# A change to a kernel

A Trainium2 kernel in Tile. Each change is traced through the code before it is run; then its result is given, and at the end why.

## The inputs

From the reference program:

~~~python
D_MODEL = 1024
BATCH = 1
SEQ = 1024
DEPTH = 1
CHUNK = 64
Q_BLOCK = 128
NORM_EPS = 1e-6
MLA_HEADS = 8
MLA_Q_RANK = 384
MLA_KV_RANK = 256
MLA_NOPE = 64
MLA_ROPE = 32
MLA_QK_DIM = MLA_NOPE + MLA_ROPE
MLA_V = 64
ROPE_THETA = 10000.0
FOX_HEADS = 8
FOX_HEAD_DIM = 64
FOX_WIDTH = FOX_HEADS * FOX_HEAD_DIM
SSM_HEADS = 16
SSM_HEAD_DIM = 64
SSM_INNER = SSM_HEADS * SSM_HEAD_DIM
SSM_GROUPS = 2
SSM_STATE = 128
SSM_CONV = 4
SSM_XBC = SSM_INNER + 2 * SSM_GROUPS * SSM_STATE
D_FF = 2816
FFN_CONV = 3
N_BRANCH = 3
MLA_OUT = MLA_HEADS * MLA_V
MLA_IN = MLA_Q_RANK + MLA_KV_RANK + MLA_ROPE
FOX_IN = 3 * FOX_WIDTH + FOX_HEADS
SSM_IN = SSM_INNER + SSM_XBC + SSM_HEADS
GATE_IN = N_BRANCH * D_MODEL
D_IN = MLA_IN + FOX_IN + SSM_IN + GATE_IN
kernel_name = "hybrid_mla_fox_ssd_gated_block"
~~~

The reference program's inputs, by name, type and shape:

~~~text
x: float32 [1, 1024, 1024]
positions: int32 [1, 1024]
norm_mix_g: float32 [1, 1024]
w_in: float32 [1, 1024, 7864]
b_gate: float32 [1, 3072]
mla_q_norm_g: float32 [1, 384]
mla_w_uq: float32 [1, 384, 768]
mla_kv_norm_g: float32 [1, 256]
mla_w_ukv: float32 [1, 256, 1024]
mla_q_gain: float32 [1, 96]
mla_k_gain: float32 [1, 96]
fox_q_gain: float32 [1, 64]
fox_k_gain: float32 [1, 64]
fox_b_f: float32 [1, 8]
ssm_conv_w: float32 [1, 4, 1536]
ssm_conv_b: float32 [1, 1536]
ssm_dt_bias: float32 [1, 16]
ssm_A_log: float32 [1, 16]
ssm_D: float32 [1, 16]
ssm_norm_g: float32 [1, 1024]
w_br_mla: float32 [1, 512, 1024]
w_br_fox: float32 [1, 512, 1024]
w_br_ssm: float32 [1, 1024, 1024]
w_out: float32 [1, 1024, 1024]
norm_ffn_g: float32 [1, 1024]
ffn_w_up: float32 [1, 1024, 5632]
ffn_conv_w: float32 [1, 3, 5632]
ffn_conv_b: float32 [1, 5632]
ffn_w_down: float32 [1, 2816, 1024]
~~~

## The kernel

This version passes the check below. Parts that the changes do not touch are left out, as marked.

~~~python
import math
from contextlib import ExitStack
import numpy as np
import concourse.bass as bass
import concourse.tile as tile
from concourse import mybir
from concourse.masks import make_identity
from concourse._compat import with_exitstack
F32 = mybir.dt.float32
F32R = mybir.dt.float32r
BF16 = mybir.dt.bfloat16
I32 = mybir.dt.int32
# ... lines 13 to 15 left out
PSUM = bass.MemoryType.PSUM
DRAM = bass.MemoryType.DRAM
P = 128
D = 1024
S = 1024
NT = S // P
NK = D // P
# ... lines 23 to 29 left out
NFH = NFF // 2
def f32(ap):
    return ap.bitcast(F32)
@with_exitstack
def block_kernel(ctx: ExitStack, tc: tile.TileContext, x, positions, norm_mix_g, w_in, b_gate,
# ... lines 35 to 39 left out
    V, A, G, T, SY = nc.vector, nc.scalar, nc.gpsimd, nc.tensor, nc.sync
    def TP(name, bufs, **kw):
        if kw.get("space") != DRAM:
            kw["reuse_waits"] = "tile"
        return tc.tile_pool(name=name, bufs=bufs, **kw)
# ... lines 45 to 53 left out
    def scratch(shape, name, dt=F32):
        return dp.tile(shape, dt, name=name, tag=name)
# ... lines 56 to 62 left out
    g_d = [scratch([NK, P, S], f"g_d{b}") for b in range(3)]
    att_d = [scratch([512, S], f"att_d{b}") for b in range(2)]
    cum_d = scratch([2, P, P], "cum_d")
    ys_d = scratch([NK, P, S], "ys_d")
# ... lines 67 to 80 left out
    G.affine_select(out=tri, in_=ones, compare_op=ALU.is_ge, fill=0.0, base=0,
                    pattern=[[1, P]], channel_multiplier=-1)
    strict = const([P, P], F32, "strict")
    G.affine_select(out=strict, in_=ones, compare_op=ALU.is_gt, fill=0.0, base=0,
                    pattern=[[-1, P]], channel_multiplier=1)
    mssd = const([P, 4, P], BF16, "mssd")
    G.memset(mssd, 0.0)
    G.affine_select(out=mssd, in_=mssd, compare_op=ALU.is_ge, fill=NEG, base=0,
                    pattern=[[0, 4], [1, P]], channel_multiplier=-1)
    mfox = const([P, P], BF16, "mfox")
    G.memset(mfox, 0.0)
    G.affine_select(out=mfox, in_=mfox, compare_op=ALU.is_ge, fill=NEG, base=0,
                    pattern=[[-1, P]], channel_multiplier=1)
# ... lines 94 to 96 left out
    def bcast(src, n, name, pool=None):
# ... lines 98 to 103 left out
    pc_n = const([P, NK], F32, "pc_n")
# ... lines 105 to 109 left out
    def uid(s):
        cnt[0] += 1
        return f"{s}_{cnt[0]}"
    def split(h, l, src, he=None, le=None):
        he = he or A
        le = le or V
        i = A.activation(h, src, AF.Copy) if he is A else he.tensor_copy(h, src)
        return i, le.tensor_sub(l, src, f32(h))
    def rsqrt(pool, y, v, n):
        yi = pool.tile([P, n], I32, name=uid("rs_i"), tag="rs_i")
        V.tensor_single_scalar(yi, v.bitcast(I32), 1, op=ALU.logical_shift_right)
# ... lines 121 to 123 left out
        for _ in range(3):
# ... lines 125 to 131 left out
    def mm3(ps, lh, ll, rh, rl, nk):
        n = 3 * nk
        i = 0
        for k in range(nk):
            for a, b in ((lh, rh), (lh, rl), (ll, rh)):
                T.matmul(ps, a(k), b(k), start=(i == 0), stop=(i == n - 1))
                i += 1
# ... lines 139 to 142 left out
    def norm_tile(pool, tag, spool, psp, xt, gbc, h, l, t, ptag):
# ... lines 144 to 149 left out
        A.activation(xn, xt, AF.Square, accum_out=ss)
# ... lines 151 to 158 left out
        half, c0 = t // 4, (t % 4) * P
        for g in range(2):
            pt = psp.tile([P, 4, P], F32, name=uid("pt"), tag=ptag, bufs=2)
# ... lines 162 to 164 left out
            hs = h[half][:, 4 * g:4 * g + 4, c0:c0 + P]
# ... lines 166 to 169 left out
    def tok(hl, t):
        half, c0 = t // 4, (t % 4) * P
# ... lines 172 to 175 left out
    psp = pjp.enter_context(TP("psb", 1, space=PSUM))
    def acc(name="acc", tag="mm"):
        return psp.tile([P, 512], F32, name=uid(name), tag=tag, bufs=4 if tag == "mm" else 2)
    def tps(shape=None):
        return psp.tile(shape or [P, 4, P], F32, name=uid("tp"), tag="tp", bufs=2)
# ... lines 181 to 234 left out
        V.scalar_tensor_tensor(out=ra, in0=rc, scalar=-1.0, in1=rc, op0=ALU.mult, op1=ALU.max)
# ... lines 236 to 238 left out
        A.activation(cos, ra, AF.Sin, bias=hpi, scale=-1.0)
# ... lines 240 to 244 left out
        pt = psp.tile([P, 84], F32, name="pcp", tag="tp", bufs=2)
        T.transpose(pt, pr, ident[0:84, 0:84])
        A.activation(pc_g, pt, AF.Copy, scale=0.5)
# ... lines 248 to 257 left out
        pt = psp.tile([P, NK], F32, name="pcn", tag="tp", bufs=2)
        T.transpose(pt, pr, ident[0:NK, 0:NK])
        A.activation(pc_n, pt, AF.Copy)
        for col, src, sc in ((gq_col, mla_q_gain, 96.0 ** -0.5), (gk_col, mla_k_gain, 1.0)):
# ... lines 262 to 265 left out
        for col, src, sc in ((fq_col, fox_q_gain, 0.125), (fk_col, fox_k_gain, 1.0)):
# ... lines 267 to 292 left out
                raw = mp.tile([P, 1, 512], F32, name=uid("raw"), tag="raw", bufs=3)[:, 0, :]
# ... lines 294 to 303 left out
        def load_cols(k0, k1, c0=0, c1=672):
# ... lines 305 to 307 left out
                raw = mp.tile([P, 1, 672], F32, name=uid("raw"), tag="sq", bufs=1)
            else:
                raw = mp.tile([P, 1, 512], F32, name=uid("raw"), tag="raw", bufs=3)[:, :, 0:c1 - c0]
# ... lines 311 to 383 left out
            raw = fvp.tile([P, 2, 256], F32, name=uid("raw"), tag="vr", bufs=2)
# ... lines 385 to 397 left out
                raw = zrp.tile([P, 2, 512], F32, name=uid("raw"), tag="zr", bufs=4)
            else:
                raw = f32(fpl.tile([P, 2, 512], F32R, name=uid("raw"), tag=("wh", "wl")[k // 2 % 2]))
            SY.dma_start(raw, w_inv[:, k:k + 2, c0:c0 + 512])
            raws.append((k, raw))
    def heads_turn(t, qn, kn):
        for src, col, dsts in ((qn, gq_col, (q_h, q_l)), (kn, gk_col, (k_h, k_l))):
            for g in range(2):
# ... lines 406 to 409 left out
                sl = mp.tile([96, 4, P], F32R, name=uid("sl"), tag="sl")
# ... lines 411 to 415 left out
    with ExitStack() as pm:
# ... lines 417 to 431 left out
        for t in range(NT):
# ... lines 433 to 443 left out
            for i in range(2):
# ... lines 445 to 449 left out
                hs = slice(4 * i, 4 * i + 4)
# ... lines 451 to 492 left out
        k, raw = raws.pop(0)
# ... lines 494 to 499 left out
    for _ in range(NK // 2):
# ... lines 501 to 503 left out
    fpl = pfl.enter_context(TP("fill", 2, side="right"))
# ... lines 505 to 513 left out
    def ft(n, shape=(P, NT, 24), d=F32):
        return fp.tile(list(shape), d, name=n, tag=n)
# ... lines 516 to 520 left out
        V.scalar_tensor_tensor(out=yn, in0=yv, scalar=-1.0, in1=yv, op0=ALU.mult, op1=ALU.min)
# ... lines 522 to 531 left out
        V.scalar_tensor_tensor(out=q_, in0=q_, scalar=1.0, in1=s_, op0=ALU.add, op1=ALU.mult)
        V.tensor_scalar_max(mn[:, :, 8:24], yv[:, :, 8:24], 0.0)
        V.scalar_tensor_tensor(out=dt, in0=q_[:, :, 8:24], scalar=2.0, in1=mn[:, :, 8:24],
                               op0=ALU.mult, op1=ALU.add)
        V.tensor_scalar_min(mn[:, :, 0:8], yv[:, :, 0:8], 0.0)
        V.scalar_tensor_tensor(out=lf, in0=q_[:, :, 0:8], scalar=-2.0, in1=mn[:, :, 0:8],
                               op0=ALU.mult, op1=ALU.add)
# ... lines 539 to 543 left out
        V.scalar_tensor_tensor(out=dtA, in0=dt, scalar=-1.0,
                               in1=Ab.unsqueeze(1).to_broadcast([P, NT, 16]), op0=ALU.mult, op1=ALU.mult)
# ... lines 546 to 555 left out
        Fh, Fl = (fpl.tile([8, S], F32R, name=n, tag="t4", bufs=4) for n in ("Fh", "Fl"))
# ... lines 557 to 586 left out
        pt = tps([P, P])
# ... lines 588 to 591 left out
    with px:
# ... lines 593 to 605 left out
        waiting = []
        def turned(which, t, qn):
# ... lines 608 to 612 left out
            sl = xp.tile([P, 4, P], F32R, name=uid("fsl"), tag="fsl", bufs=2)
# ... lines 614 to 620 left out
        with tc.manual_schedule(engines={mybir.EngineType.PE, mybir.EngineType.DVE, mybir.EngineType.Activation}):
            for i, which in enumerate((3, 0, 1, 4)):
                wh, wl = w5[i]
                for t in range(NT):
# ... lines 625 to 635 left out
                    if waiting and waiting[0][0] <= units - 2:
                        turned(*waiting.pop(0)[1:])
# ... lines 638 to 644 left out
                    else:
# ... lines 646 to 656 left out
                        waiting.append((units, which, t, qn))
    pf.close()
    pjp.close()
    def load_w(pool, src, nk=NK, he=None, le=None):
        raw = pool.tile([P, nk, P], F32, name=uid("wr"), tag="wr")
        SY.dma_start(raw, src)
        h = pool.tile([P, nk, P], F32R, name=uid("wh"), tag="wh")
        l = pool.tile([P, nk, P], F32R, name=uid("wl"), tag="wl")
        split(h, l, raw, he, le)
        return h, l
# ... lines 667 to 682 left out
        if h is not None and any(e is h for e in queue):
            run_until(h[0])
    class Ring:
# ... lines 686 to 688 left out
        def get(self):
            pool, shape, dt, tag, bufs = self.a
# ... lines 691 to 697 left out
    def fill_load(c0):
        raw, rl = f_wr.get()
        SY.dma_start(raw, w_inv[:, :, c0:c0 + P])
        h, _ = f_wh.get()
        l, _ = f_wl.get()
        later(4.0, lambda: A.activation(h, raw, AF.Copy))
        rl[0] = later(5.3, lambda: V.tensor_sub(l, raw, f32(h)))
        return h, l, rl
    def conv_done(j, u, ul, t0):
        a, al = f_t4.get()
# ... lines 708 to 727 left out
        al[0] = step(1.0, out(512, S))
        ul[0] = step(0.0, lambda: SY.dma_start(xbc_d[j], u))
    def all_fill():
        conv = [("c", j, C_XBC + j * P) for j in range(12)]
        gates = [(b, j, C_G + b * D + j * P) for b in (1, 0, 2) for j in range(NK)]
        blocks = list(gates)
        for n in range(12):
            blocks.insert(20 * n // 11, conv[n])
        nxt = fill_load(blocks[0][2])
        for n, (kind, j, c0) in enumerate(blocks):
            wh, wl, rl = nxt
            if n + 1 < len(blocks):
                nxt = fill_load(blocks[n + 1][2])
            force(rl[0])
            u, ul = f_t4.get()
            for half in range(2):
                ps, pl = f_ps.get()
                hs = slice(512 * half, 512 * half + 512)
# ... lines 746 to 751 left out
                if kind == "c":
                    fn = lambda ps=ps, hs=hs, u=u: A.activation(u[:, hs], ps, AF.Copy)
                else:
                    fn = lambda ps=ps, hs=hs, u=u, r=8 * kind + j: A.activation(
                        u[:, hs], ps, AF.Tanh, bias=pc_g[:, r:r + 1], scale=0.5)
                pl[0] = later(1.4, fn)
                if half == 1:
                    if kind == "c":
                        conv_done(j, u, ul, 2.2)
                    else:
                        ul[0] = later(2.0, lambda u=u, g=g_d[kind][j]: SY.dma_start(g, u))
                yield 1.3
    fill = all_fill()
    owed = [0.0]
    def advance(gen):
        c = next(gen, None)
        if c is not None:
# ... lines 769 to 771 left out
    def merge(streams, fill_us):
        st = [[e[0], max(e[1], 0.01), 0.0, e[2] if len(e) > 2 else 0.0] for e in streams]
        owed[0] += fill_us
        if owed[0] > 0.65:
            st.append([fill, owed[0], 0.0, 0.0])
        while st:
            s_ = min(st, key=lambda e: e[3] + (1.0 - e[3]) * e[2] / e[1])
            if s_[0] is fill and s_[2] >= s_[1] - 0.65:
# ... lines 780 to 783 left out
            if c is None:
# ... lines 785 to 787 left out
    class Head:
        pass
    def load_head(pool, br, h):
        o = Head()
        o.br, o.h = br, h
        t = [pool.tile([P, S], F32R, name=uid(n), tag=n) for n in ("qk0", "qk1", "qk2", "qk3")]
# ... lines 794 to 800 left out
        for i, r, src in parts:
            n = src.shape[1]
            SY.dma_start(f32(t[i][r:r + n, :]), src[h])
# ... lines 804 to 813 left out
    def score_row(o, i, pn):
# ... lines 815 to 817 left out
        p_, _ = a_pm.get()
        nmx, _ = a_nmx.get()
        rs, rl = a_rs.get()
        pss = []
        qs = slice(i * P, i * P + P)
        for ci, (a, b) in enumerate(chunks):
            ps, pl = a_s.get()
            w = max(b - a, 256)
            last = ci == len(chunks) - 1
            for i_, (q_, k_) in enumerate(o.passes):
                T.matmul(ps[:, :w], q_[:, qs], k_[:, a:a + w], start=i_ == 0,
                         stop=not last and i_ == len(o.passes) - 1)
            if last:
                T.matmul(ps[:, b - a - P:b - a], identb, mask, start=False, stop=True)
            c = len(o.passes) * w / 2400
            later(c + 0.1, lambda ps=ps, ci=ci, a=a, b=b: V.reduce_max(
                nmx[:, ci:ci + 1], ps[:, :b - a], axis=AX, negate=True))
            pss.append((ps, pl))
            if not last:
# ... lines 837 to 844 left out
        def norm():
# ... lines 846 to 848 left out
            G.tensor_scalar(p_[:, 0:n * P], p_[:, 0:n * P], rs[:, 3:4], 0.0, op0=ALU.mult, op1=ALU.add)
        rl[0] = later(c + 2.6, norm)
        pn.append((p_, rl))
# ... lines 852 to 855 left out
    def values(o, jp, pn):
        po = o_acc[:, jp % 2, :]
        def pv(kp, th, tl):
            full = kp < jp
            k0, k1 = 2 * kp, 2 * kp + 1
            T.matmul(po, o.vv[:, k0, :], th[:, 0:256], start=kp == 0, stop=False)
# ... lines 862 to 868 left out
            T.matmul(po, o.vv[:, k0, :], tl[:, 0:256], start=False, stop=not full)
        def done():
            o1, l1 = a_o1.get()
            o2, l2 = a_o2.get()
            later(0.3, lambda: A.activation(o1, po[64:128, :], AF.Copy))
            o_last[jp % 2] = later(0.31, lambda: A.activation(o2, po[0:64, :], AF.Copy))
            def fin():
                V.tensor_add(o2, o2, o1)
                SY.dma_start(att_d[o.br][o.h * 64:o.h * 64 + 64, jp * 256:jp * 256 + 256], o2)
            l1[0] = l2[0] = later(2.2, fin)
        for _, rl in pn:
            force(rl[0])
        for kp in range(jp + 1):
# ... lines 882 to 887 left out
            th, _ = a_th.get()
            tl, _ = a_tl.get()
            c = 0.11 * off / P
            later(c + 0.05, lambda th=th, pt=pt, off=off: A.activation(th[:, :off], pt[:, :off], AF.Copy))
            pl[0] = later(c + 0.6, lambda th=th, tl=tl, pt=pt, off=off: V.tensor_sub(
                tl[:, :off], pt[:, :off], f32(th[:, :off])))
            pend.append((pv, kp, th, tl, pl, jp, done if kp == jp else None))
# ... lines 895 to 901 left out
    def run_pv():
        pv, kp, th, tl, pl, jp, done = pend.pop(0)
# ... lines 904 to 907 left out
        if done is not None:
# ... lines 909 to 915 left out
    with ExitStack() as pt__:
        atp = pt__.enter_context(TP("atp", 2))
        psp = pt__.enter_context(TP("psa", 1, space=PSUM))
        atp_lead = atp.tile([P, 64], F32, name="lead4", tag="lead4", bufs=1)
        a_pm = Ring(atp, [P, S], F32, "pm", 6)
# ... lines 921 to 924 left out
        a_s = Ring(psp, [P, 512], F32, "s", 3)
        a_tp = Ring(psp, [P, 512], F32, "tp", 2)
        o_acc = psp.tile([P, 2, 256], F32, name="o", tag="o")
        with tc.manual_schedule(engines={mybir.EngineType.PE, mybir.EngineType.DVE}):
# ... lines 929 to 931 left out
            heads = {0: load_head(atp, *names[0])}
            load_values(atp, heads[0])
            done = []
            for n in range(len(units) + 2):
                st, share = [], 0.0
                if n < len(units):
                    hn_, jp = units[n]
                    if jp == 0 and hn_ + 1 < 16:
                        heads[hn_ + 1] = load_head(atp, *names[hn_ + 1])
                    if jp == 3 and hn_ + 1 < 16:
                        load_values(atp, heads[hn_ + 1])
                    pn = []
                    done.append((heads[hn_], jp, pn))
                    share += cost_s(jp)
                    st.append((scores(heads[hn_], jp, pn), cost_s(jp, len(heads[hn_].passes))))
                if n >= 2:
                    share += cost_v(done[n - 2][1])
                    st.append((values(*done[n - 2]), cost_v(done[n - 2][1])))
# ... lines 950 to 955 left out
    with ExitStack() as ps__:
        pool = ps__.enter_context(TP("ssp", 2))
        psp = ps__.enter_context(TP("pss", 1, space=PSUM))
        Db = bcast(ssm_D[0], 16, "Db", pool)
        ind, _ = f_t4.get()
# ... lines 961 to 980 left out
        def load_xs(o, c):
            o.xs, _ = f_t4.get()
            o.xs = o.xs.rearrange("p (j s) -> p j s", j=8)
            SY.dma_start(o.xs, xbc_d[0:8, :, c * P:c * P + P].rearrange("j p s -> p j s"))
        def hb(t, c, hs=slice(0, 16)):
            return t[:, c, hs].unsqueeze(2).to_broadcast([P, hs.stop - hs.start, 64])
        def ssd_a(o, c):
# ... lines 988 to 991 left out
            for g in range(2):
                pt = psp.tile([P, 512], F32, name=uid("stp"), tag="ts", bufs=2)
                for j in range(4):
                    T.transpose(pt[:, j * P:j * P + P], o.xs[:, 4 * g + j, :], ident)
                A.activation(xT[:, 512 * g:512 * g + 512], pt, AF.Copy)
# ... lines 997 to 1003 left out
            split(o.xdt[:, :, 0:64], o.xdt[:, :, 64:128], xd)
# ... lines 1005 to 1010 left out
            for g in range(2):
                hs = slice(8 * g, 8 * g + 8)
                pcb = psp.tile([P, 512], F32, name=uid("pcb"), tag="seg", bufs=2)
# ... lines 1014 to 1017 left out
                A.activation(o.bT[:, g, :], pcb[:, P:2 * P], AF.Copy)
                yield 0.33
                for q in range(2):
                    pse = psp.tile([P, 512], F32, name=uid("pse"), tag="seg", bufs=2)
# ... lines 1022 to 1030 left out
                    split(Eh, El, E)
                    o.E.append((Eh, El))
                    yield 0.43
        def ssd_b(o, c, prev):
            zt, _ = f_t4.get()
            SY.dma_start(zt, z_d[c * P:c * P + P, :])
            for g in range(2):
                hs = slice(8 * g, 8 * g + 8)
                for q in range(2):
                    py = psp.tile([P, 4, P], F32, name=uid("py"), tag="py", bufs=2)
# ... lines 1041 to 1044 left out
                    h4 = slice(8 * g + 4 * q, 8 * g + 4 * q + 4)
# ... lines 1046 to 1048 left out
                if prev is not None:
                    po = psp.tile([P, 512], F32, name=uid("pof"), tag="ts", bufs=2)
                    T.matmul(po, o.bc[:, 2 + g, :], prev.hst[:, hs, :], start=True, stop=True)
                    tmp = pool.tile([P, 8, 64], F32, name=uid("yo"), tag="yo", bufs=1)
                    V.tensor_mul(tmp, po.rearrange("p (h d) -> p h d", d=64), hb(ea, c, hs))
                    V.tensor_add(o.y[:, hs, :], o.y[:, hs, :], tmp)
                    yield 0.86
            if c + 1 < NT:
                o.hst = pool.tile([P, 16, 64], F32, name=uid("hst"), tag="hst")
                for g in range(2):
                    hs = slice(8 * g, 8 * g + 8)
                    ps_ = psp.tile([P, 512], F32, name=uid("pst"), tag="ts", bufs=2)
                    T.matmul(ps_, o.bT[:, g, :], o.xdd[:, hs, :], start=True, stop=True)
                    psv = ps_.rearrange("p (h d) -> p h d", d=64)
                    if prev is None:
                        V.tensor_copy(o.hst[:, hs, :], psv)
                    else:
                        V.tensor_mul(o.hst[:, hs, :], prev.hst[:, hs, :], hb(cdec, c, hs))
                        V.tensor_add(o.hst[:, hs, :], o.hst[:, hs, :], psv)
                    yield 0.86
            yf = o.y.rearrange("p h d -> p (h d)")
            V.scalar_tensor_tensor(out=yf, in0=yf, scalar=0.5, in1=zt, op0=ALU.mult, op1=ALU.mult)
            o.yT = pool.tile([P, 8, P], F32, name=uid("yT"), tag="yT", bufs=1)
            ss = pool.tile([P, 1], F32, name=uid("yss"), tag="yss")
            A.activation(o.yT.rearrange("p j s -> p (j s)"), yf, AF.Square, accum_out=ss)
            v = pool.tile([P, 1], F32, name=uid("yv1"), tag="yv1")
            V.tensor_scalar(v, ss, 1.0 / D, EPS, op0=ALU.mult, op1=ALU.add)
            r = pool.tile([P, 1], F32, name=uid("yr1"), tag="yr1")
            rsqrt(pool, r, v, 1)
            A.activation(yf, yf, AF.Copy, scale=r)
        def ssd_c(o, c):
            yf = o.y.rearrange("p h d -> p (h d)")
            for g in range(2):
# ... lines 1082 to 1088 stand in the diff
            obj = {c: Head() for c in range(NT)}
            load_bc(obj[0], 0)
            seg_rows(0)
            for q in range(4):
                seg_cols(0, q)
            load_xs(obj[0], 0)
            merge([], 10.0)
            for c in range(NT + 2):
                st = []
                if c < NT:
                    st.append((ssd_a(obj[c], c), 3.26))
                if 0 <= c - 2 < NT:
                    st.append((ssd_c(obj[c - 2], c - 2), 0.88, 0.6 if c <= NT else 0.9))
                if 0 <= c - 1 < NT:
                    st.append((ssd_b(obj[c - 1], c - 1, obj.get(c - 2)), 6.6, 0.25 if c < NT else 0.1))
                merge(st, FILL_SSD[c])
            for _ in range(4):
# ... lines 1106 to 1157 stand in the diff
    def whl():
        turn[0] += 1
        pool, bufs = (fp3, 1) if turn[0] % 3 == 0 else (fpl, 2)
        return (pool.tile([P, NK, P], F32R, name=uid(n), tag=n, bufs=bufs) for n in ("wh", "wl"))
    pt3 = ExitStack()
    t3p = pt3.enter_context(TP("t3p", 1, side="right"))
    T3f = t3p.tile([P, 4, 512], F32, name="T3f", tag="T3f")
    psp = ctx.enter_context(TP("psf", 1, space=PSUM))
    h2h, h2l = mh, ml
    def norm2(t, xt):
        xn = fpl.tile([P, D], F32, name=uid("xn"), tag="t4", bufs=4)
        ss = t3p.tile([P, 1], F32, name=uid("nss"), tag="nss", bufs=2)
        A.activation(xn, xt, AF.Square, accum_out=ss)
        v = t3p.tile([P, 1], F32, name=uid("nv"), tag="nv", bufs=2)
        V.tensor_scalar(v, ss, 1.0 / D, EPS, op0=ALU.mult, op1=ALU.add)
        r = t3p.tile([P, 1], F32, name=uid("nr"), tag="nr", bufs=2)
        rsqrt(t3p, r, v, 1)
        V.scalar_tensor_tensor(out=xn, in0=xt, scalar=r, in1=gff, op0=ALU.mult, op1=ALU.mult)
        half, c0 = t // 4, (t % 4) * P
        cs = slice(c0, c0 + P)
        pts = []
        for g in range(2):
            pt = psp.tile([P, 4, P], F32, name=uid("pt"), tag="mm", bufs=2)
# ... lines 1181 to 1183 left out
            pts.append(pt)
            if half == 0 or g == 1:
                hs = h2h[half][:, 4 * g:4 * g + 4, cs]
                A.activation(hs, pt, AF.Copy)
                V.tensor_sub(h2l[half][:, 4 * g:4 * g + 4, cs], pt, f32(hs))
        if half == 1:
            b12 = xrp.tile([P, 4, P], F32, name=uid("b12"), tag="b12", bufs=1)
            A.activation(b12, pts[0], AF.Copy)
# ... lines 1192 to 1195 left out
            hs = h2h[1][:, 0:4, cs]
            A.activation(hs, b12, AF.Copy)
            V.tensor_sub(h2l[1][:, 0:4, cs], b12, f32(hs))
    upv = ffn_w_up[0].rearrange("(k p) c -> p k c", p=P)
    def raws(i):
        out_ = []
        if i % 2 and i > 1:
            two = t3p.tile([P, 2, NK, P], F32, name=uid("wr2"), tag="T3f")
        for n, j in enumerate((i, i + NFF)):
            if i % 2 and i > 1:
                raw = two[:, n]
            else:
                raw = fpl.tile([P, NK, P], F32, name=uid("wr"), tag="wr", bufs=2)
            SY.dma_start(raw, upv[:, :, j * P:j * P + P])
            out_.append(raw)
        return out_
    def halves(raw, n=NK):
        if n == 4:
            h, l = (upb.tile([P, n, P], F32R, name=uid(t), tag=t) for t in ("h22", "l22"))
        else:
# ... lines 1216 to 1228 stand in the diff
    FIRST = 4
    order2 = tc.manual_schedule(engines={mybir.EngineType.PE})
    order2.__enter__()
    po_ = ExitStack()
    ops = [po_.enter_context(TP(f"op{i}", 1)) for i in range(5)]
    wov = w_out[0].rearrange("(k p) c -> p k c", p=P)
    oh, ol = [], []
    for nh in range(2):
        hl = []
        for kk in range(2):
            h, l = (ops[4 if nh else 2 * kk + i].tile([P, 4, 512], F32R, name=uid(n), tag=f"{n}{nh}{kk}")
                    for i, n in enumerate(("woh", "wol")))
            hl.append((h, l))
            for k in range(0, 4, 2):
                late = nh == 0 and kk == 1
                raw = fpl.tile([P, 2, 512], F32, name=uid("raw"), tag="t4" if late else "wr", bufs=4 if late else 2)
                SY.dma_start(raw, wov[:, 4 * kk + k:4 * kk + k + 2, 512 * nh:512 * nh + 512])
                if nh == 0:
                    for i in range(2):
                        e = split(h[:, k + i, :], l[:, k + i, :], raw[:, i, :])
                    if kk == 0 and k == 2:
                        pass
                else:
                    split(h[:, k:k + 2, :], l[:, k:k + 2, :], raw)
        oh.append([hl[k // 4][0][:, k % 4, :] for k in range(NK)])
        ol.append([hl[k // 4][1][:, k % 4, :] for k in range(NK)])
    xrp = po_.enter_context(TP("x2p", 1))
    gff = bcast(norm_ffn_g[0], D, "gff", xrp)
    x2r = [None] * NT
    first = {}
    FORDER = (1, 2, 0, 3)
    units = [(t, nh) for nh in range(2) for t in range(3)] + [(t, nh) for t in range(3, NT) for nh in range(2)]
    head = [psp.tile([P, 512], F32, name=uid("wo"), tag="up", bufs=6) for _ in range(3)]
    def wo_part(p, t, nh, k0, k1):
        th, tl = tok(mh, t), tok(ml, t)
        for k in range(k0, k1):
# ... lines 1265 to 1268 left out
    for t, nh in units:
        ns = slice(512 * nh, 512 * nh + 512)
        if nh == 0 and 4 <= t < 4 + FIRST:
            n = FORDER[t - 4]
            if n == 0:
                r0 = raws(pairs[0])
                raw = r0[0]
            else:
                raw = fpl.tile([P, NK, P], F32, name=uid("wr"), tag="t4", bufs=4)
                SY.dma_start(raw, upv[:, :, pairs[n] * P:pairs[n] * P + P])
            first[n] = halves(raw) if n < 3 else raw
        if nh == 0:
            x2r[t] = xrp.tile([P, D], F32, name=uid("x2"), tag="x2", bufs=4)
            SY.dma_start(x2r[t], x[0, t * P:(t + 1) * P, :])
        early = nh == 0 and t < 3
        p = head[t] if early else psp.tile([P, 512], F32, name=uid("wo"), tag="up", bufs=6)
        wo_part(p, t, nh, 4 if early else 0, NK)
        V.tensor_add(x2r[t][:, ns], p, x2r[t][:, ns])
        if nh == 1:
# ... lines 1288 to 1295 stand in the diff
    def p1(n):
        a_[n] = bank("ua")
        product(a_[n], first[n], 0, *B11)
    for n in FORDER[:3]:
        p1(n)
    norm2(NT - 1, x2r[NT - 1])
    po_.close()
    pcb = ExitStack()
# ... lines 1304 to 1314 stand in the diff
        A.activation(done_[n][:, 512:], a_[n], AF.Copy)
    def p2(n):
        product(a_[n], first[n], 4, *B21, first=False)
        A.activation(done_[n][:, 0:512], a_[n], AF.Copy)
    for n in FORDER[:3]:
        keep_p1(n)
    p2(1)
    hB = halves(r0[1])
    p2(2)
    cbp = pcb.enter_context(TP("cb", 1))
    cbh = cbp.tile([P, 12, 512], F32R, name="cbh", tag="cbh")
    cbl = cbp.tile([P, 12, 512], F32R, name="cbl", tag="cbl")
    upa = pcb.enter_context(TP("upa", 1))
    T2, T3, T4 = [(rows(cbh, k), rows(cbl, k)) for k in (0, 4, 8)]
    tf = [T3f[:, k, :] for k in range(4)]
    def t_split(t):
        for k in range(4):
            i = A.activation(t[0][k], tf[k], AF.Copy)
            if t is not T3:
# ... lines 1334 to 1343 left out
    def tmp(name, bufs=1):
        return upa.tile([P, 512], F32, name=uid(name), tag=name, bufs=bufs)
    def finish_pair(i, cg, cv):
        av = []
        for j, c in ((i, cg), (i + NFF, cv)):
            a = fpl.tile([P, S], F32, name=uid("fa"), tag="t4", bufs=4)
            A.activation(a, c, AF.Identity, bias=pc_f2[:, 44 + j:45 + j], scale=pc_f2[:, j:j + 1])
            for d in (1, 2):
                w = pc_f1[:, 44 * (2 - d) + j:44 * (2 - d) + j + 1]
                V.scalar_tensor_tensor(out=a[:, d:], in0=c[:, :S - d], scalar=w, in1=a[:, d:],
                                       op0=ALU.mult, op1=ALU.add)
            av.append(a)
# ... lines 1356 to 1358 left out
    b0 = bank("ub")
    product(b0, hB, 0, *B11)
    f1 = tmp("e5")
    A.activation(f1, b0, AF.Copy)
    p2(0)
    t_split(T3)
    product(b0, hB, 4, *B21, first=False)
    cv = fpl.tile([P, S], F32, name=uid("cv"), tag="t4", bufs=4)
    A.activation(cv[:, 0:512], b0, AF.Copy)
    t_sums(True)
    c0_ = bank("uc")
    product(c0_, first[0], 0, *T1)
    first[3] = halves(first[3])
    product(c0_, first[0], 4, *B22, first=False)
# ... lines 1373 to 1375 left out
    d0 = bank("ud")
    product(d0, hB, 0, *T1)
    product(d0, hB, 4, *B22, first=False)
    p2(3)
    V.tensor_add(done_[0][:, 512:], c0_, done_[0][:, 512:])
    V.tensor_add(cv[:, 512:], d0, f1)
    plain = (pairs[0], done_[0], cv)
    for n, i in list(enumerate(pairs))[1:]:
        early = n < FIRST
        ri, rj = raws(i)
        if early:
            cg = done_[n]
        else:
            hA = halves(ri)
            cg = upb.tile([P, S], F32, name=uid("cg"), tag="cg", bufs=FIRST)
            a0 = bank("ua")
            product(a0, hA, 0, *B11)
            A.activation(cg[:, 512:], a0, AF.Copy)
        e1 = cg[:, 512:]
        S12, S34 = sums(ri, rj)
        hS12 = halves(S12)
        hS34 = halves(S34)
        h22 = halves(rj[:, 4:8, :], 4)
# ... lines 1399 to 1401 left out
        else:
            b0 = bank("ub")
            product(b0, hS12, 4, *T2)
        if not early:
            product(a0, hA, 4, *B21, first=False)
        c0_ = bank("uc")
        product(c0_, hS12, 0, *T1)
        if n == 1:
            b0 = bank("ub")
            product(b0, hS12, 4, *T2)
        d0 = bank("ud")
        product(d0, hS34, 0, *T3)
        e5 = tmp("e5")
        A.activation(e5, c0_, AF.Copy)
        e7 = tmp("e7")
        A.activation(e7, d0, AF.Copy)
        product(c0_, hS34, 4, *B22, first=False)
        if n == 1:
            finish_pair(*plain)
        X = tmp("X", 2)
        V.tensor_add(X, b0, e1)
        product(d0, h22, 0, *T4, first=False)
        cv = fpl.tile([P, S], F32, name=uid("cv"), tag="t4", bufs=4)
        if not early:
            A.activation(cg[:, 0:512], a0, AF.Copy)
        Y = tmp("Y")
        G.tensor_add(Y, e5, e7)
        G.tensor_add(cv[:, 512:], X, Y)
        V.tensor_add(cg[:, 512:], c0_, X)
        V.tensor_add(cv[:, 0:512], d0, X)
# ... lines 1432 to 1434 left out
    wsrc = {"P1": lambda k: wd[k, :, 0:512], "P2": lambda k: wd[k + NFH, :, 0:512],
# ... lines 1436 to 1443 left out
    def load_step(n):
        name, k = steps[n // NFH], n % NFH
        early = n < EARLY
        if early:
            h, l = (e.rearrange("p k s -> p (k s)") for e in whl())
            raw = fpl.tile([P, S], F32, name=uid("dr"), tag="wr" if n < 2 else "t4", bufs=2 if n < 2 else 4)
        else:
            h, l = (dr[0].tile([P, S], F32R, name=uid("dr"), tag=t, bufs=5) for t in ("dh", "dl"))
            raw = dr[0].tile([P, S + 512], F32, name=uid("dr"), tag="dr", bufs=5)
        x0, w0, *x1 = (raw[:, 512 * i:512 * i + 512] for i in range(2 if early else 3))
        src = raw[:, 0:S]
        if name == "P5":
            kept[k] = sp[0].tile([P, S], F32, name=uid("sk"), tag=f"sk{k}")
        if name in ("P5", "P6"):
            src = kept[k]
            w0 = src[:, 512:]
        blocks = {"P1": ((0, 0),), "P2": ((0, 1),), "P5": ((1, 0), (1, 1)), "P6": ((0, 0),), "P3": ((0, 1),),
                  "P7": ((0, 0), (1, 0)), "P4": ((1, 1),)}[name]
        for x_, rc in zip((x0, *x1), blocks):
            SY.dma_start(x_, ablock(*rc, k))
        SY.dma_start(w0, wsrc[name](k))
        if name == "P5":
            G.tensor_add(src[:, 0:512], x0, x1[0])
        elif name == "P6":
            G.tensor_sub(src[:, 0:512], src[:, 0:512], x0)
# ... lines 1469 to 1472 left out
        split(h, l, src)
# ... lines 1474 to 1478 left out
    dr[0] = ctx.enter_context(TP("dr", 1))
    sp[0] = ctx.enter_context(TP("sk", 1))
    ep = ctx.enter_context(TP("ep", 1))
    def group(name):
        out_ = []
        for m in range(4):
            tg, bf = ("mm", 2) if m < 2 and name != "P5" else ("up", 6)
            out_.append(psp.tile([P, 512], F32, name=uid("dn"), tag=tg, bufs=bf))
# ... lines 1487 to 1497 left out
    for pi, name in enumerate(steps):
# ... lines 1499 to 1501 left out
        ps = banks[{"P2": "P1", "P3": "P5", "P7": "P6", "P4": "P6"}.get(name, name)]
# ... lines 1503 to 1508 left out
        for k in range(NFH):
            n = pi * NFH + k
            if n >= EARLY:
                loaded.append(load_step(n))
# ... lines 1513 to 1518 left out
            for m, j in todo:
                h, l = loaded[pi * NFH + j]
                ts_ = slice(m * P, m * P + P)
                for q, (a, b) in enumerate(((h, h), (h, l), (l, h))):
                    T.matmul(ps[m], a[:, ts_], b[:, 512:], start=first_ and j == 0 and q == 0,
                             stop=j == NFH - 1 and q == 2, skip_group_check=not first_)
        for m in range(4):
            if name == "P1":
                A.activation(X_[m], ps[m], AF.Copy)
            elif name == "P6":
                V.tensor_add(X_[m], ps[m], X_[m])
            elif name == "P5":
                A.activation(Y_[m], ps[m], AF.Copy)
            elif name == "P2":
                V.tensor_add(res[m], ps[m], res[m])
                store(res[m], m, *rc)
            elif name == "P3":
                V.tensor_add(res[m], ps[m], res[m])
                G.tensor_add(res[m], res[m], X_[m])
                store(res[m], m, *rc)
            elif name == "P7":
                V.tensor_add(Y_[m], ps[m], Y_[m])
# ... lines 1541 to 1543 left out
            else:
                V.tensor_add(res[m], ps[m], X_[m])
                store(res[m], m, *rc)
    order2.__exit__(None, None, None)
_INS = ['x', 'positions', 'norm_mix_g', 'w_in', 'b_gate', 'mla_q_norm_g', 'mla_w_uq', 'mla_kv_norm_g',
        'mla_w_ukv', 'mla_q_gain', 'mla_k_gain', 'fox_q_gain', 'fox_k_gain', 'fox_b_f', 'ssm_conv_w',
        'ssm_conv_b', 'ssm_dt_bias', 'ssm_A_log', 'ssm_D', 'ssm_norm_g', 'w_br_mla', 'w_br_fox',
        'w_br_ssm', 'w_out', 'norm_ffn_g', 'ffn_w_up', 'ffn_conv_w', 'ffn_conv_b', 'ffn_w_down']
_OUTS = [((1, 1024, 1024), 'float32')]
def kernel(**inputs):
# ... lines 1554 to 1559 left out
    for name in _INS:
        a = np.ascontiguousarray(inputs[name])
        arrays[f"in_{name}_dram"] = a
        args.append(nc.dram_tensor(f"in_{name}_dram", a.shape, _mybir.dt.from_np(a.dtype), kind="ExternalInput").ap())
    for i, (shape, dtype) in enumerate(_OUTS):
        d = _mybir.dt.from_np(np.dtype(dtype))
        args.append(nc.dram_tensor(f"out_{i}_dram", shape, d, kind="ExternalOutput").ap())
# ... lines 1567 to 1570 left out
~~~

## The check

Each version is built for the chip and then run in the instruction-level simulator with its race detector on. The run must end, and the outputs must be finite and agree with the reference within bounds. A version can fail by a data race, a semaphore race, a deadlock, NaN or inf, wrong values, a read of memory that it has not written, or a refusal by the build. The simulator fills memory that was never written with NaN and refuses most reads of bytes that still belong to an earlier tile. Tile gives a tile its slot at its first write; tiles of one tag take their slots in the order in which the code first writes them, while other ready work may be reordered; a deadlock over slots is found when the kernel is built.

## Change 1, to the kernel above

~~~diff
--- before.py
+++ after.py
@@ -1082,7 +1082,8 @@
                 pt = psp.tile([P, 512], F32, name=uid("stp"), tag="ts", bufs=2)
                 for j in range(4):
                     T.transpose(pt[:, j * P:j * P + P], yf[:, (4 * g + j) * P:(4 * g + j + 1) * P], ident)
-                A.activation(o.yT[:, 4 * g:4 * g + 4, :], pt.rearrange("p (j s) -> p j s", j=4), AF.Copy)
+                for j in range(4 * g, 4 * g + 4):
+                    A.activation(o.yT[:, j, :], pt[:, j % 4 * P:j % 4 * P + P], AF.Copy, scale=pc_n[:, j:j + 1])
                 yield 0.44
             SY.dma_start(ys_d[:, :, c * P:c * P + P].rearrange("j p s -> p j s"), o.yT)
         with tc.manual_schedule(engines={mybir.EngineType.PE}):
@@ -1106,52 +1107,197 @@
                 if advance(fill) is None:
                     break
     mix.close()
+    def product(ps, hl, k0, rh, rl, first=True):
+        n = 0
+        for k in range(4):
+            h, l = hl[0][:, k0 + k, :], hl[1][:, k0 + k, :]
+            for a, b in ((h, rh[k]), (h, rl[k]), (l, rh[k])):
+                T.matmul(ps, a, b, start=first and n == 0, stop=n == 11, skip_group_check=not first)
+                n += 1
+    def rows(t, k0):
+        return [t[:, k0 + k, :] for k in range(4)]
+    def weight_sums(S12, S34, ri, rj):
+        G.tensor_add(S12[:, 0:4, :], rj[:, 0:4, :], rj[:, 4:8, :])
+        G.tensor_sub(S12[:, 4:8, :], S12[:, 0:4, :], ri[:, 0:4, :])
+        G.tensor_sub(S34[:, 0:4, :], ri[:, 0:4, :], rj[:, 0:4, :])
+        G.tensor_sub(S34[:, 4:8, :], ri[:, 4:8, :], S12[:, 4:8, :])
     with ExitStack() as pe_:
+        slots = [pe_.enter_context(TP(f"slot{i}", 1)) for i in range(4)]
         mgs = [pe_.enter_context(TP(f"mg{i}", 1)) for i in range(4)]
-        mp_ = pe_.enter_context(TP("mgp", 1))
+        trp = pe_.enter_context(TP("tr", 1))
         psp = pe_.enter_context(TP("pse", 6, space=PSUM))
         merged = [mgs[j // 2].tile([P, S], F32, name=f"mg{j}", tag=f"mg{j}") for j in range(NK)]
+        def slot(i, shape, d=F32R):
+            return slots[i].tile(shape, d, name=uid("op"), tag="op", bufs=4)
         while advance(fill) is not None:
             pass
         run_until(clk[0] + 100.0)
         mh, ml = alloc_hn()
-        for b, wsrc, nk in ((1, w_br_fox, 4), (0, w_br_mla, 4), (2, w_br_ssm, 8)):
-            ah, al = [], []
-            for k in range(nk):
-                raw = fpl.tile([P, S], F32, name=uid("ar"), tag="t4", bufs=4)
-                SY.dma_start(raw, ys_d[k] if b == 2 else att_d[b][k * P:k * P + P, :])
-                h = mp_.tile([P, S], F32R, name=uid("ah"), tag="ah", bufs=8)
-                l = mp_.tile([P, S], F32R, name=uid("al"), tag="al", bufs=8)
-                if b == 2:
-                    A.activation(h, raw, AF.Copy, scale=pc_n[:, k:k + 1])
-                    V.scalar_tensor_tensor(out=l, in0=raw, scalar=pc_n[:, k:k + 1], in1=f32(h),
-                                           op0=ALU.mult, op1=ALU.subtract)
-                else:
-                    split(h, l, raw)
-                ah.append(h)
-                al.append(l)
-            wv = wsrc[0].rearrange("(k p) c -> p k c", p=P)
-            for j in range(NK):
-                wh, wl = load_w(fpl, wv[:, :, j * P:j * P + P], nk)
-                g = fpl.tile([P, S], F32, name=uid("gl"), tag="t4", bufs=4)
-                SY.dma_start(g, g_d[b][j])
-                for half in range(2):
-                    hs = slice(512 * half, 512 * half + 512)
-                    ps = psp.tile([P, 512], F32, name=uid("ybr"), tag="half")
-                    mm3(ps, lambda k: wh[:, k, :], lambda k: wl[:, k, :],
-                        lambda k: ah[k][:, hs], lambda k: al[k][:, hs], nk)
-                    m = merged[j][:, hs]
-                    V.scalar_tensor_tensor(out=m if b == 1 else g[:, hs], in0=g[:, hs], scalar=1.0, in1=ps,
-                                           op0=ALU.add, op1=ALU.mult)
-                    if b == 0:
-                        G.tensor_add(m, m, g[:, hs])
-                    if b == 2:
-                        V.tensor_add(m, m, g[:, hs])
-                        i0 = A.activation(mh[half][:, j, :], m, AF.Copy, scale=0.5)
-                        i1 = V.scalar_tensor_tensor(out=ml[half][:, j, :], in0=m, scalar=0.5,
-                                                    in1=f32(mh[half][:, j, :]), op0=ALU.mult, op1=ALU.subtract)
-                        if j == NK - 1 and half == 0:
-                            last = (i0, i1)
+        where = {1: (0, 0), 3: (0, 4), 4: (1, 0), 2: (1, 4)}
+        tsum = {i: (rows(mh[a], k), rows(ml[a], k)) for i, (a, k) in where.items()}
+        MANUAL = {mybir.EngineType.PE, mybir.EngineType.DVE, mybir.EngineType.Activation}
+        pieces = {}
+        def sums_load(n):
+            k, q = n // 4, n % 4 * P
+            r = pieces[n] = trp.tile([P, 4, P], F32, name=uid("tr"), tag="tr", bufs=3)
+            for i in range(2):
+                SY.dma_start(r[:, 2 * i:2 * i + 2, :],
+                             ys_d[k + 4 * i].rearrange("p (h c) -> p h c", h=2)[:, :, q:q + P])
+            G.tensor_sub(r[:, 0:2, :], r[:, 1:4:2, :], r[:, 0:2, :])
+        def sums_dst(n, a):
+            k, q = n // 4, n % 4 * P
+            return mh[a][:, k:k + 5:4, q:q + P], ml[a][:, k:k + 5:4, q:q + P]
+        def sums_take(n, a):
+            r = pieces[n]
+            if a:
+                V.tensor_sub(r[:, 3, :], r[:, 3, :], r[:, 0, :])
+                V.tensor_sub(r[:, 2, :], r[:, 2, :], r[:, 3, :])
+            split(*sums_dst(n, a), r[:, 2 * a:2 * a + 2, :])
+        def tok_block(k, half, sl, raw=None):
+            if raw is None:
+                raw = fpl.tile([P, 2, 512], F32, name=uid("ar"), tag="t4", bufs=4)
+            SY.dma_start(raw, ys_d[k:k + 2, :, 512 * half:512 * half + 512].rearrange("k p c -> p k c"))
+            h, l = slot(sl, [P, 2, 512]), slot(sl, [P, 2, 512])
+            split(h, l, raw)
+            return [(h[:, i, :], l[:, i, :]) for i in range(2)]
+        def whole(b, k):
+            raw = fpl.tile([P, S], F32, name=uid("ar"), tag="t4", bufs=4)
+            SY.dma_start(raw, att_d[b][k * P:k * P + P, :])
+            h, l = slot(2 * (1 - b), [P, S]), slot(2 * (1 - b) + 1, [P, S])
+            split(h, l, raw)
+            return h, l
+        wvs = [w[0].rearrange("(k p) c -> p k c", p=P) for w in (w_br_mla, w_br_fox, w_br_ssm)]
+        def weights(s):
+            return load_w(fpl, wvs[1 - s // NK][:, :, s % NK * P:s % NK * P + P], 4)
+        heads = {1: [whole(1, k) for k in range(4)], 0: []}
+        ready = {0: weights(0)}
+        blocks = []
+        order1 = tc.manual_schedule(engines=MANUAL)
+        order1.__enter__()
+        for s in range(2 * NK):
+            b, j = 1 - s // NK, s % NK
+            if s + 1 < 2 * NK:
+                ready[s + 1] = weights(s + 1)
+            g = fpl.tile([P, S], F32, name=uid("gl"), tag="t4", bufs=4)
+            SY.dma_start(g, g_d[b][j])
+            sums_load(s)
+            if s:
+                sums_take(s - 1, 0)
+            wh, wl = ready.pop(s)
+            for half in range(2):
+                hs = slice(512 * half, 512 * half + 512)
+                ps = psp.tile([P, 512], F32, name=uid("ybr"), tag="half")
+                mm3(ps, lambda k: wh[:, k, :], lambda k: wl[:, k, :],
+                    lambda k: heads[b][k][0][:, hs], lambda k: heads[b][k][1][:, hs], 4)
+                m = merged[j][:, hs]
+                V.scalar_tensor_tensor(out=m if b == 1 else g[:, hs], in0=g[:, hs], scalar=1.0, in1=ps,
+                                       op0=ALU.add, op1=ALU.mult)
+                if b == 0:
+                    G.tensor_add(m, m, g[:, hs])
+                if half == 0 and s:
+                    sums_take(s - 1, 1)
+                if half == 0 and 2 <= s < 6:
+                    heads[0].append(whole(0, s - 2))
+                if half == 0 and 9 <= s < 13:
+                    blocks += tok_block(2 * (s - 9), 0, (s - 9) // 2)
+        for a in range(2):
+            sums_take(2 * NK - 1, a)
+        def halfbank():
+            return psp.tile([P, 512], F32, name=uid("ybr"), tag="half")
+        def rounded(js, half):
+            for j in js:
+                m = merged[j][:, 512 * half:512 * half + 512]
+                A.activation(mh[half][:, j, :], m, AF.Copy, scale=0.5)
+                V.scalar_tensor_tensor(out=ml[half][:, j, :], in0=m, scalar=0.5, in1=f32(mh[half][:, j, :]),
+                                       op0=ALU.mult, op1=ALU.subtract)
+        def operand(raw):
+            h, l = (fpl.tile([P, NK, P], F32R, name=uid(n), tag=n) for n in ("wh", "wl"))
+            split(h, l, raw)
+            return h, l
+        def add(o, src, c, half):
+            hs = slice(512 * half, 512 * half + 512)
+            V.scalar_tensor_tensor(out=o.g[c][:, hs], in0=o.g[c][:, hs], scalar=1.0, in1=src,
+                                   op0=ALU.add, op1=ALU.mult)
+            V.tensor_add(merged[c][:, hs], merged[c][:, hs], o.g[c][:, hs])
+        def pair_raws(j):
+            o = Head()
+            o.j, o.r = j, [fpl.tile([P, NK, P], F32, name=uid("wr"), tag="wr") for _ in range(2)]
+            for r, c in zip(o.r, (j, j + 4)):
+                SY.dma_start(r, wvs_ssm[:, :, c * P:c * P + P])
+            return o
+        def pair_sums(o):
+            o.g = {}
+            for c in (o.j, o.j + 4):
+                o.g[c] = fpl.tile([P, S], F32, name=uid("gl"), tag="t4", bufs=4)
+                SY.dma_start(o.g[c], g_d[2][c])
+            o.S12, o.S34 = (fpl.tile([P, NK, P], F32, name=uid(n), tag="t4", bufs=4) for n in ("S12", "S34"))
+            weight_sums(o.S12, o.S34, *o.r)
+        wvs_ssm = wvs[2]
+        o = pair_raws(0)
+        o.hA = operand(o.r[0])
+        pair_sums(o)
+        o.hS12 = operand(o.S12)
+        prev = None
+        for j in range(4):
+            tail = j == 3
+            a0, c0_, d0, b0 = (halfbank() for _ in range(4))
+            product(a0, o.hA, 0, *[[blk[i] for blk in blocks[0:4]] for i in range(2)])
+            if prev:
+                V.tensor_add(e5, prev.d0, X)
+            else:
+                temps = [slot(3, [P, 2, 512], F32) for _ in range(3)]
+                (e1, X), (e5, e7), (Y, _) = ([t[:, i, :] for i in range(2)] for t in temps)
+                last22 = slot(3, [P, NK, P])
+            o.hS34 = operand(o.S34)
+            if not prev:
+                for k, t in zip((4, 6), temps[1:]):
+                    blocks += tok_block(k, 1, 2, t)
+                Y11, Y21, Y22 = ([[blk[i] for blk in blocks[4 * n:4 * n + 4]] for i in range(2)] for n in range(3))
+            else:
+                add(prev, e1, prev.j, 1)
+                add(prev, Y, prev.j + 4, 1)
+                add(prev, e5, prev.j + 4, 0)
+            h22 = last22[:, 0:4, :], last22[:, 4:8, :]
+            split(*h22, o.r[1][:, 4:8, :])
+            if tail:
+                order1.__exit__(None, None, None)
+                order1 = tc.manual_schedule(engines={mybir.EngineType.PE})
+                order1.__enter__()
+            A.activation(e1, a0, AF.Copy)
+            product(c0_, o.hS12, 0, *tsum[1])
+            A.activation(e5, c0_, AF.Copy)
+            if tail:
+                rounded(range(3), 0)
+            else:
+                nxt = pair_raws(j + 1)
+            product(a0, o.hA, 4, *Y21, first=False)
+            add(o, a0, j, 0)
+            product(d0, o.hS34, 0, *tsum[3])
+            A.activation(e7, d0, AF.Copy)
+            G.tensor_add(Y, e5, e7)
+            if tail:
+                rounded((3, 4, 5, 6), 0)
+            else:
+                nxt.hA = operand(nxt.r[0])
+                pair_sums(nxt)
+            product(c0_, o.hS34, 4, *Y22, first=False)
+            product(b0, o.hS12, 4, *tsum[2])
+            V.tensor_add(X, b0, e1)
+            V.tensor_add(e1, c0_, X)
+            G.tensor_add(Y, X, Y)
+            if not tail:
+                nxt.hS12 = operand(nxt.S12)
+            product(d0, h22, 0, *tsum[4], first=False)
+            o.d0, prev = d0, o
+            if not tail:
+                o = nxt
+        V.tensor_add(e5, d0, X)
+        add(o, e5, 7, 0)
+        rounded((7,), 0)
+        add(o, e1, 3, 1)
+        add(o, Y, 7, 1)
+        rounded(range(NK), 1)
+        order1.__exit__(None, None, None)
     psg.close()
     fp3 = ctx.enter_context(TP("fill3", 1, side="right"))
     turn = [0]
@@ -1216,13 +1362,6 @@
             h, l = whl()
         split(h, l, raw)
         return h, l
-    def product(ps, hl, k0, rh, rl, first=True):
-        n = 0
-        for k in range(4):
-            h, l = hl[0][:, k0 + k, :], hl[1][:, k0 + k, :]
-            for a, b in ((h, rh[k]), (h, rl[k]), (l, rh[k])):
-                T.matmul(ps, a, b, start=first and n == 0, stop=n == 11, skip_group_check=not first)
-                n += 1
     def bank(name):
         return psp.tile([P, 512], F32, name=uid(name), tag="up", bufs=6)
     pairs = list(range(NFF))
@@ -1288,8 +1427,6 @@
             SY.dma_start(x2_d[t], x2r[t])
             if t > 0:
                 norm2(t - 1, x2r[t - 1])
-    def rows(t, k0):
-        return [t[:, k0 + k, :] for k in range(4)]
     B11, B21 = [(rows(h2h[0], k), rows(h2l[0], k)) for k in (0, 4)]
     T1, B22 = [(rows(h2h[1], k), rows(h2l[1], k)) for k in (0, 4)]
     a_, done_ = {}, {}
@@ -1304,11 +1441,8 @@
     upb = pcb.enter_context(TP("upb", 1))
     def sums(ri, rj):
         S12 = upb.tile([P, NK, P], F32, name=uid("S12"), tag="S12")
-        G.tensor_add(S12[:, 0:4, :], rj[:, 0:4, :], rj[:, 4:8, :])
-        G.tensor_sub(S12[:, 4:8, :], S12[:, 0:4, :], ri[:, 0:4, :])
         S34 = upb.tile([P, NK, P], F32, name=uid("S34"), tag="S34")
-        G.tensor_sub(S34[:, 0:4, :], ri[:, 0:4, :], rj[:, 0:4, :])
-        G.tensor_sub(S34[:, 4:8, :], ri[:, 4:8, :], S12[:, 4:8, :])
+        weight_sums(S12, S34, ri, rj)
         return S12, S34
     def keep_p1(n):
         done_[n] = upb.tile([P, S], F32, name=uid("cg"), tag="cg", bufs=FIRST)
~~~

### Trace

**Step 1, the hunks.**
- `ssd_c`: one copy of a `[P,4,P]` block becomes four `[P,P]` activations scaled by `pc_n[:, j:j+1]`, into `o.yT`.
- `product` and `rows` move up. `weight_sums` is new and is called from `sums`.
- The branch merge is rewritten. Pools `slot0..3` (tag `op`, bufs 4) and `tr` (bufs 3) replace `mgp`. Fox and MLA run in 16 turns. The SSM branch becomes four pairs of seven half-size products.
- The SSM pairs use `fpl` tags `wr`, `wh`, `wl` and `t4`, PSUM tag `half` (6 bufs), and `mh`/`ml` as storage for the transformed right operands.
- `order1` is a manual schedule over PE, DVE and Activation, narrowed to PE in the last pair.

**Step 2, the scale in `ssd_c`.** For g = 1, j runs 4..7 and `j % 4 * P` gives 0, 128, 256, 384, the columns the transposes wrote. `pc_n` is `[P, NK]` and is filled in the setup. A per-partition scale with Copy is legal on ScalarE. The old code applied the same column k at the load, so scaling has only moved ahead of `ys_d`. No fault here.

**Step 3, `op` slots by count.** Fox `whole(1,k)` puts four tiles of 4096 bytes in slot pools 0 and 1. MLA `whole(0,k)` puts four in pools 2 and 3 at s = 2..5. At s = 9 and 10 `tok_block` takes pool 0, at 11 and 12 pool 1. The Fox tiles were last read at s = 7, ahead of those writes. At j = 0 `temps` (3) and `last22` (1) take pool 3 and two `tok_block` calls take pool 2, after the last MLA product at s = 15. Every count is exactly four.

**Step 4, is the block order right?** The first four calls append rows 0..7 of half 0, and the two calls at j = 0 append rows 4..7 of half 1. So `Y11` = blocks 0..3, `Y21` = 4..7, `Y22` = 8..11. At j = 0 `blocks[0:4]` already exists for the first product. That list is sound.

**Step 5, the transformed operands.** `sums_load(n)` fills `r` as (Y11, Y12, Y21, Y22) pieces for row k and k + 4, with q = 0..384. Then `r[0:2] = r[1:4:2] - r[0:2]` gives Y12−Y11 and Y22−Y12. The second expression reads r[1] and r[3] and writes r[0] and r[1]: element 0 reads r[1] before element 1 overwrites it, provided the stream ascends. GpSimd takes each core's stream forward, and element 1 reads r[3], so the values hold. `sums_take(n,1)` then makes Y22−T1 and Y21−T3. The destinations `k:k+5:4` give rows k and k + 4, matching `where`. n runs 0..15, so k = 0..3 and all four q are covered.

**Step 6, PSUM.** Each pair takes a0, c0_, d0 and b0; `prev.d0` also lives into the next pair. Six banks hold pair 1's a0 and c0_ beside pair 0's, and pair 0's a0 is read by `add(o, a0, j, 0)` well before. No bank shortage arises there.

**Step 7, the `wh`/`wl` slots.** `operand` calls `fpl.tile([P, NK, P], F32R, ..., tag=n)` with no `bufs`. The pool is `TP("fill", 2, side="right")`, and `whl` names `bufs` 2 for the same pool and tags. Question: how many operands are live at once? Before the loop:
- `o.hA = operand(o.r[0])` takes one slot.
- `o.hS12 = operand(o.S12)` takes the second.

Inside j = 0, `product(a0, o.hA, 0, ...)` reads hA. Then `o.hS34 = operand(o.S34)` wants a third. hA still has `product(a0, o.hA, 4, *Y21, first=False)` ahead of it, and hS12 has both the c0_ and b0 products ahead. Neither slot is free.

**Step 8, does the order let one be freed?** The second hA product overwrites a0, so it must follow `A.activation(e1, a0, AF.Copy)`. That activation comes later on Activation than the activation inside `operand(o.S34)`. `order1` fixes Activation, DVE and PE in code order at j = 0. The chain is: the hS34 split waits for hA's slot; hA's slot waits for the Y21 product on PE; that product waits for the copy of a0 into e1; the copy stands behind the hS34 split on Activation. Freeing hS12 instead needs the b0 product, which stands behind the Y21 product on PE. The cycle is closed with two slots. The definition of `f_wh` is in left-out lines, but the printed uses all give two.

**Step 9, `t4` between pairs.** Bufs are 4. `pair_sums` at j = 0 takes two g tiles, S12 and S34. `pair_sums(nxt)` wants four more. S12 and S34 are free after their splits, so the new g pair takes those. `nxt.S12` and `nxt.S34` then need the old g tiles, and these are still read by `add(prev, e1, prev.j, 1)`, `add(prev, Y, ...)` and `add(prev, e5, ...)` in j = 1. On DVE those adds stand behind the subtraction of `nxt.hS12 = operand(nxt.S12)`, which reads `nxt.S12`. This is a second cycle, independent of the first and also fixed by the manual order.

**Step 10, the `wr` slots.** `pair_raws(j + 1)` takes both after `split(*h22, o.r[1][:, 4:8, :])` and after the weight sums. All of these reads precede it in code, so it closes.

**Step 11, the temporaries across pairs.** e5, e1 and Y of the previous pair are read by the three adds before `A.activation(e1, a0, ...)`, the e5 copy and the new Y. X is read into e5 before it is rewritten. The arithmetic is consistent.

**Step 12, rounding in the tail.** `rounded(range(3), 0)` overwrites rows 0..2 of `mh[0]` after the `tsum[1]` product, and rows 3..6 go after the `tsum[3]` product. Row 7 and half 1 wait for the last products. By tile dependencies these are write-after-read and are ordered.

**Step 13, weighing.** Values, PSUM and slot pools look right. Two slot cycles stand under a fixed order on Activation and DVE: three `wh` operands in two slots at j = 0, and six live `t4` tiles in four slots at the first pair change. The first is met earlier, and neither depends on timing. The forecast is a deadlock over slots found at build. The residual doubt is the left-out `Ring` lines, which might declare a larger count for `wh`, though the `t4` cycle would remain.

Verdict before the run: it deadlocks (chance of passing: 8 in 100).

### Result

The version deadlocked.

~~~text
DeadlockException: Deadlock detected!
Tile wh_4484_14336 (needed by I-14338, InstActivation from kernel.py::116) is waiting for a slot of tag 'wh' of pool 'fill' (bufs=2); all of that tag's slots are held by wh_4468_14298, wh_4474_14312.
Tile wr_4491_14367 (needed by I-14369, InstDMACopy from kernel.py::1226) is waiting for a slot of tag 'wr' of pool 'fill' (bufs=2); all of that tag's slots are held by wr_4467_14295, wr_4490_14366.
Tile gl_4495_14404 (needed by I-14405, InstDMACopy from kernel.py::1232) is waiting for a slot of tag 't4' of pool 'fill' (bufs=4); all of that tag's slots are held by S34_4473_14307, gl_4470_14302, gl_4471_14304, gl_4494_14402.
If the tiles on a line above must be live at the same time, raise bufs= for their tag or give some of them another tag.
  line 1701, in kernel: with _tile.TileContext(nc, schedule_with_timeline_sim=True) as tc:
~~~

## Trying a fix

Steps 7 to 9 found it: wh_4484 is `o.hS34`, held out by `hA` (wh_4468) and `hS12` (wh_4474). The `wr` and `t4` lines queue behind it, and the second cycle remains. Operands and gates must be first written after the last readers of their slots.

~~~diff
--- before.py
+++ after.py
@@ -1226,9 +1226,10 @@
                 SY.dma_start(r, wvs_ssm[:, :, c * P:c * P + P])
             return o
-        def pair_sums(o):
+        def pair_gates(o):
             o.g = {}
             for c in (o.j, o.j + 4):
                 o.g[c] = fpl.tile([P, S], F32, name=uid("gl"), tag="t4", bufs=4)
                 SY.dma_start(o.g[c], g_d[2][c])
+        def pair_sums(o):
             o.S12, o.S34 = (fpl.tile([P, NK, P], F32, name=uid(n), tag="t4", bufs=4) for n in ("S12", "S34"))
             weight_sums(o.S12, o.S34, *o.r)
@@ -1249,5 +1250,4 @@
                 (e1, X), (e5, e7), (Y, _) = ([t[:, i, :] for i in range(2)] for t in temps)
                 last22 = slot(3, [P, NK, P])
-            o.hS34 = operand(o.S34)
             if not prev:
                 for k, t in zip((4, 6), temps[1:]):
@@ -1258,4 +1258,5 @@
                 add(prev, Y, prev.j + 4, 1)
                 add(prev, e5, prev.j + 4, 0)
+            pair_gates(o)
             h22 = last22[:, 0:4, :], last22[:, 4:8, :]
             split(*h22, o.r[1][:, 4:8, :])
@@ -1272,4 +1273,5 @@
                 nxt = pair_raws(j + 1)
             product(a0, o.hA, 4, *Y21, first=False)
+            o.hS34 = operand(o.S34)
             add(o, a0, j, 0)
             product(d0, o.hS34, 0, *tsum[3])
@@ -1279,5 +1281,4 @@
                 rounded((3, 4, 5, 6), 0)
             else:
-                nxt.hA = operand(nxt.r[0])
                 pair_sums(nxt)
             product(c0_, o.hS34, 4, *Y22, first=False)
@@ -1287,4 +1288,5 @@
             G.tensor_add(Y, X, Y)
             if not tail:
+                nxt.hA = operand(nxt.r[0])
                 nxt.hS12 = operand(nxt.S12)
             product(d0, h22, 0, *tsum[4], first=False)
~~~

`hS34` now takes the slot of `hA` after its second product, and the next `hA` and `hS12` follow the last products of `hS12` and `hS34`, so two operands are live. In `t4`, two sums and two gates make four: the next gates load after the three late adds. No bytes are added and the arithmetic is unchanged. Open risks are the space total with the new `tr` pool and some value fault that the deadlock hid. Chance of passing: 82 in 100.

The patched version passed the check.

The run confirms that the patched order builds and passes in the simulator; the patched version was not run on a chip. It cures the fault at its source, with the products and their arithmetic kept. It gives up building `hS34` and the next `hA` early, and loading the next gates a pair ahead. Moving the `t4` gates was not tested apart from moving the operands. More `wh`/`wl` slots, if space allows, would be another cure for the first cycle alone; the one in `t4` would remain.

## Why change 1 failed

The rule comes from the code's slot counts and its manual schedule: a new tile's first write must not stand, on a fixed engine, ahead of an instruction that the release of its slot depends on. Before the change the operand slots were safe because each `load_w` pair was read only by the products of its own turn and no operand was carried past the next one's build. In `t4` it is a reader of the new tile, the subtraction of `operand(nxt.S12)`, that stands on DVE ahead of the late adds that the release of the old gates depends on.

On a chip. The build stops while the instructions are being ordered, so no program exists and nothing reaches a chip.

The trace in hindsight. Steps 7 and 8 decided it, and the build bore them out. Step 5 is false in "Y21−T3": the subtrahend is r[3], by then Y22−T1, which `where` stores as `tsum[2]`, while `tsum[3]` is Y22−Y12. Step 8 is false where it says that the second hA product overwrites a0: with `first=False` it adds to a0, though it must still follow the copy of the first partial sum. Step 9's second `t4` cycle follows from the code but was not run on its own: the failing build stopped while the first cycle still held S34. The patched version removes both cycles together: each operand is now built after the last product of the one whose slot it takes, and each pair's gates load after the late adds of the pair before. Step 13's doubt over the `Ring` lines is settled by the build's report of two slots for `wh`.

To carry over. When tiles under a manual schedule share a tag with few slots, list for each new tile the last reader of the slot it must take, and check that nothing on that reader's path stands behind the new tile's own first write, or behind a reader of the new tile, on a fixed engine.
